# A change to a kernel

A Trainium2 kernel in raw Bass. Each change is traced through the code before it is run; then its result is given, and at the end why.

## The inputs

From the reference program:

~~~python
D_MODEL = 1024
BATCH = 1
SEQ = 128
DEPTH = 2
DEC_BATCH = 1
DEC_SEQ = 256
PAST_LEN = 128
GRID_W = 64
N_MIXERS = 2
N_LAYERS_A = (DEPTH + 1) // 2
N_LAYERS_B = DEPTH // 2
HD_A = 64
H_A = D_MODEL // (2 * HD_A)
H_B = 16
HD_B = D_MODEL // H_B
NA_KH = 8
NA_KW = 16
ROPE_BASE = 10000.0
N_GROUPS = 4
EXP_PER_GROUP = 8
N_EXPERTS = N_GROUPS * EXP_PER_GROUP
TOP_K = 2
D_EXPERT = 512
MOE_BLOCK = 128
Q_BLOCK = 128
LN_EPS = 1e-5
DEEPNORM_ALPHA = (2.0 * DEPTH) ** 0.25
DEEPNORM_BETA = (8.0 * DEPTH) ** -0.25
kernel_name = 'hybrid_diffattn_natten_hmoe_prefix_step'
_drawn_inputs = setup_inputs
def setup_inputs(seed: int = 0) -> dict:
    key = jax.random.key(seed)
    ks = jax.random.split(key, 26)
    f32 = jnp.float32
    D = D_MODEL
    def nrm(k, shape, scale):
        return jax.random.normal(k, shape, f32) * scale
    return {
        'x_prompt': nrm(ks[0], (BATCH, SEQ, D), 1.0),
        'x_sample': nrm(ks[1], (DEC_BATCH, DEC_SEQ, D), 1.0),
        'cache_a_k': nrm(ks[2], (DEC_BATCH, N_LAYERS_A, PAST_LEN, 2 * H_A, HD_A), 1.0),
        'cache_a_v': nrm(ks[3], (DEC_BATCH, N_LAYERS_A, PAST_LEN, H_A, 2 * HD_A), 1.0),
        'cache_b_k': nrm(ks[4], (DEC_BATCH, N_LAYERS_B, PAST_LEN, H_B, HD_B), 1.0),
        'cache_b_v': nrm(ks[5], (DEC_BATCH, N_LAYERS_B, PAST_LEN, H_B, HD_B), 1.0),
        'c': nrm(ks[6], (DEC_BATCH, D), 1.0),
        'c_ctx': nrm(ks[7], (D,), 1.0),
        'w_ada': nrm(ks[8], (DEPTH, D, 6 * D), 0.5 * D ** -0.5),
        'b_ada': nrm(ks[9], (DEPTH, 6 * D), 0.02),
        'ln_g': 1.0 + nrm(ks[10], (DEPTH, 2, D), 0.02),
        'ln_b': nrm(ks[11], (DEPTH, 2, D), 0.02),
        'w_qkv_a': nrm(ks[12], (N_LAYERS_A, D, 3 * D), D ** -0.5),
        'lam_a': nrm(ks[13], (N_LAYERS_A, 4, HD_A), 0.1),
        'subln_a': 1.0 + nrm(ks[14], (N_LAYERS_A, 2 * HD_A), 0.02),
        'w_o_a': nrm(ks[15], (N_LAYERS_A, D, D), DEEPNORM_BETA * D ** -0.5),
        'w_qkv_b': nrm(ks[16], (N_LAYERS_B, D, 3 * D), D ** -0.5),
        'rpb_b': nrm(ks[17], (N_LAYERS_B, H_B, 2 * NA_KH - 1, 2 * NA_KW - 1), 0.02),
        'w_o_b': nrm(ks[18], (N_LAYERS_B, D, D), DEEPNORM_BETA * D ** -0.5),
        'w_rg': nrm(ks[19], (DEPTH, D, N_GROUPS), D ** -0.5),
        'b_rg': nrm(ks[20], (DEPTH, N_GROUPS), 0.01),
        'w_re': nrm(ks[21], (DEPTH, D, N_EXPERTS), D ** -0.5),
        'b_re': nrm(ks[22], (DEPTH, N_EXPERTS), 0.01),
        'w_gate': nrm(ks[23], (DEPTH, N_EXPERTS, D, D_EXPERT), D ** -0.5),
        'w_up': nrm(ks[24], (DEPTH, N_EXPERTS, D, D_EXPERT), D ** -0.5),
        'w_down': nrm(ks[25], (DEPTH, N_EXPERTS, D_EXPERT, D), DEEPNORM_BETA * D_EXPERT ** -0.5),
    }
def setup_inputs(seed=0):
    import zlib
    import numpy as np
    out = dict(_drawn_inputs(seed))
    spreads = {}
    factors = {'cache_b_k': 6.238,
     'cache_b_v': 5.197,
     'lam_a': 8.0,
     'subln_a': 31.501,
     'rpb_b': 200.0,
     'b_rg': 54.463,
     'b_re': 64.0}
    for name, (base, spread) in spreads.items():
        noise = np.random.default_rng([zlib.crc32(name.encode()), seed]).standard_normal(out[name].shape)
        drawn = base * np.exp(spread * noise) if base else spread * noise
        out[name] = jnp.asarray(drawn.astype(out[name].dtype))
    for name, factor in factors.items():
        out[name] = (out[name] * factor).astype(out[name].dtype)
    return out
~~~

## The kernel

This version passes the check below. Parts that the changes do not touch are left out, as marked.

~~~python
from contextlib import ExitStack
import math
import numpy as np
import concourse.bass as bass
from concourse import mybir
P = 128
D = 1024
KD = D // P
NT = 3
LAYERS = 2
HEADS = 16
HD = 64
PAIRS = HEADS // 2
NE = 32
NG = 4
# ... lines 16 to 21 stand in the diff
W = 2 * FW
WD = D // G
# ... lines 24 to 30 stand in the diff
GRID_W = 64
NA_KH, NA_KW = 8, 16
ROWS = 256 // GRID_W
BM = 6
# ... lines 35 to 39 left out
WO_N = 4
BIG = 1e30
F32 = mybir.dt.float32
F32R = mybir.dt.float32r
I32 = mybir.dt.int32
ACT = mybir.ActivationFunctionType
# ... lines 46 to 58 stand in the diff
    c[p, C_ID + p] = 1.0
    c[:, C_POS:C_POS + P] = p[None, :] % BLK
    c[:, C_TRI:C_TRI + P] = p[:, None] < p[None, :]
    c[:, C_ONE:C_ONE + P] = 1.0
    c[:, C_IOTA:C_IOTA + P] = p[None, :]
    c[:, C_TOK:C_TOK + NT] = p[:, None] + P * np.arange(NT)[None, :]
    t = np.arange(256)
    pos = np.stack([t // GRID_W, t % GRID_W], -1).astype(np.float32)
    quarter = HD // 4
    inv = (np.float32(10000.0) ** (-np.arange(quarter, dtype=np.float32) / np.float32(quarter))).astype(np.float32)
    ang = (pos[:, :, None] * inv).reshape(2, P, 32)
    for i in range(2):
        c[:, C_ROPE + i * 64:C_ROPE + i * 64 + 32] = np.cos(ang[i])
        c[:, C_ROPE + i * 64 + 32:C_ROPE + i * 64 + 64] = np.sin(ang[i])
    q, k = p[:, None] % 64, np.arange(GRID_W)[None, :]
# ... lines 74 to 80 stand in the diff
    return c
def backbone_kernel(nc, x_prompt, x_sample, cache_a_k, cache_a_v, cache_b_k, cache_b_v, c, c_ctx,
                    w_ada, b_ada, ln_g, ln_b, w_qkv_a, lam_a, subln_a, w_o_a, w_qkv_b, rpb_b, w_o_b,
                    w_rg, b_rg, w_re, b_re, w_gate, w_up, w_down, consts,
                    y_prompt, y_sample, new_a_k, new_a_v, new_b_k, new_b_v):
    ctx = ExitStack()
    with ctx:
        def sb(name, shape, dt=F32):
            return ctx.enter_context(nc.sbuf_tensor(name, shape, dt))
        def overlay(tensors):
            with ExitStack() as s:
                return [s.enter_context(nc.sbuf_tensor(n, shape, dt)) for n, shape, dt in tensors]
        def sem(name):
            return ctx.enter_context(nc.semaphore(name))
        def sem2(name):
            return [sem(f"{name}_{l}") for l in range(LAYERS)]
        cst = sb("cst", [P, C_ZERO])
        x = sb("x", [P, NT, D])
        modb = sb("modb", [P, 4, D])
# ... lines 100 to 122 left out
        gatew = sb("gatew", [P, 2, NT])
        sloti = sb("sloti", [P, 2 * NT], I32)
        rowi = sb("rowi", [P, NBX], I32)
        idy = sb("idy", [P, 1], I32)
# ... lines 127 to 133 stand in the diff
            ("qkv", [P, NT, 3 * D], F32), ("hT", [P, KD, NT * P], F32), ("qT", [P, KD, NT * P], F32),
            ("kT", [P, KD, 4 * P], F32), ("kctx", [P, D], F32), ("vctx", [P, D], F32), ("o", [P, NT, D], F32)])
        sb("large_region", [P, 2 * RING * CH])
        rope, t1 = overlay([("rope", [P, 4, 512], F32), ("t1", [P, D], F32)])
        (btab,) = overlay([("btab", [P, HEADS * BM * GRID_W], F32)])
        yo, xs, xg, sg, hp, hm, _, mst, mbias = overlay([
            ("yo", [P, WD], F32), ("xs", [P, KD, BLK], F32), ("xg", [P, WD], F32),
            ("sg", [P, FW], F32), ("hp", [P, FW], F32), ("hm", [P, G, BLK], F32),
            ("small_gap", [P, 3136 - (WD + KD * BLK + WD + 3 * FW)], F32), ("mst", [P, 2, 512], F32),
            ("mbias", [G, 2, 512], F32)])
# ... lines 144 to 146 left out
        probT = [hTf[:, 768 * (2 + i):768 * (3 + i)].rearrange("p (h n) -> p h n", h=2) for i in range(2)]
        oT = qT
# ... lines 149 to 154 stand in the diff
            return ps_t[:, 1024 * t:1024 * (t + 1)]
        ident = cst[:, C_ID:C_ID + P]
        ones = cst[:, C_ONE:C_ONE + P]
        tri = cst[:, C_TRI:C_TRI + P]
        mdram = nc.dram_tensor("mdram", (LAYERS, 2, 6 * D), F32).ap()
        xmod = nc.dram_tensor("xmod", (NT * P, D), F32).ap()
        ybuf = nc.dram_tensor("ybuf", (TOPK * NT * P + BLK, D), F32).ap()
        bpad = nc.dram_tensor("bpad", (2, HEADS * BM, BREP, P), F32).ap()
        ld_small = sem("ld_small")
        ld_x, ld_wr, cond_zero, lnc_ld = sem("ld_x"), sem("ld_wr"), sem("cond_zero"), sem("lnc_ld")
        st_land = [sem(f"st_land{i}") for i in range(RING)]
        st_free = sem("st_free")
        cond_rdy = sem("cond_rdy")
        mt_ps, mt_rdy, hp_act, hp_dve = sem("mt_ps"), sem("mt_rdy"), sem("hp_act"), sem("hp_dve")
        mbias_ld = sem("mbias_ld")
        mblk_saved = [sem(f"mblk_saved{i}") for i in range(2)]
        mblk_ev = sem("mblk_ev")
        mod_ld, mod_used, lnb_ld = sem("mod_ld"), sem("mod_used"), sem("lnb_ld")
# ... lines 173 to 179 stand in the diff
        qkv_done, qkv_ev = sem2("qkv_done"), sem2("qkv_ev")
        wo_done = sem2("wo_done")
        roped = sem("roped")
        qk_ps, qT_ev, kT_ev = sem2("qk_ps"), sem2("qT_ev"), sem2("kT_ev")
        sc_done, negm_rdy, exp_done, comb_done = sem2("sc_done"), sem2("negm_rdy"), sem2("exp_done"), sem2("comb_done")
        pT_done, pT_ev, pv_done, o_ev, o_rdy = sem2("pT_done"), sem2("pT_ev"), sem2("pv_done"), sem2("o_ev"), sem2("o_rdy")
# ... lines 186 to 192 stand in the diff
        idx_rdy, idy_rdy, gath = sem2("idx_rdy"), sem2("idy_rdy"), sem2("gath")
        xs_rdy, hp_rdy, ht_done, sg_rdy, hm_rdy = sem2("xs_rdy"), sem2("hp_rdy"), sem2("ht_done"), sem2("sg_rdy"), sem2("hm_rdy")
        yo_rdy, y_wr = sem2("yo_rdy"), sem2("y_wr")
        pool_steps, sp_steps = sem("pool_steps"), sem("sp_steps")
        sq_done, sq_rdy, hn_rdy = sem("sq_done"), sem("sq_rdy"), sem("hn_rdy")
        yg_ld = [[sem(f"yg_ld{l}_{t}") for t in range(NT)] for l in range(LAYERS)]
        x_rdy, y_half, nmr_rdy = sem2("x_rdy"), sem2("y_half"), sem("nmr_rdy")
        h_last, y_out = sem("h_last"), sem("y_out")
# ... lines 201 to 203 left out
        QKV_B = ADA1 + KD
        WO0.append(QKV_B + 12)
        MOE0 = [QKV_B, WO0[1] + WO_N]
# ... lines 207 to 218 left out
        def waves_of(c):
            first, count = (2 * c, 2) if c < 8 else (4 * c - 16, 4)
# ... lines 221 to 226 left out
        def wait_chunk(eng, n):
            eng.wait_ge(st_land[n % RING], 16 * (n // RING + 1))
        def table(eng, col, lo, hi):
            return eng.value_load(tabi[0:1, bass.ds(col, 1)] if not isinstance(col, int) else tabi[0:1, col:col + 1],
                                  min_val=lo, max_val=hi)
        def wait_apart(eng, step, s, value):
            eng.wait_ge(s, value)
            eng.sem_inc(step, 1)
        def taken(l, s, start):
            return (gu_used[l], start * 2 + (s // 2 + 1)) if s < GU else (dn_used[l], start * 2 + (s - GU + 1))
# ... lines 237 to 240 left out
        def _(sp):
            def load_ada(i, k):
                n = ada_chunk(i, k)
                lo = (i % 3) * CH
                sp.wait_ge(st_free, n + 1)
# ... lines 246 to 248 left out
                sp.dma_start(raw[:, n % RING, :], w_ada[i // 3].rearrange("(p k) n -> p k n", k=KD)[:, k, lo:lo + CH])\
                    .then_inc(st_land[n % RING], 16)
            for k in range(KD):
                load_ada(0, k)
            for l in range(LAYERS):
                wq = w_qkv[l].rearrange("a (k p) n -> p (a k) n", k=KD)
                for cidx in range(12):
                    n = qkv_chunk(l, cidx)
# ... lines 257 to 263 stand in the diff
                        for i, k in waves_of(cidx):
                            load_ada(i, k)
                wo = w_o[l].rearrange("a (p k) n -> p (a k) n", k=KD)
                for c in range(WO_N):
                    n = WO0[l] + c
                    sp.wait_ge(st_free, n + 1)
                    sp.dma_start(raw[:, n % RING, :].rearrange("p (k n) -> p k n", k=2),
                                 wo[:, 2 * c:2 * c + 2, :]).then_inc(st_land[n % RING], 16)
# ... lines 272 to 290 stand in the diff
                            dst = dst.rearrange("p a (k n) -> p (a k) n", k=4)
                        else:
                            src = w_down[l, bass.ds(e, 1)]
                            src = src.rearrange("a (c m p) n -> p (a c) m n", c=2, m=2)[:, s - GU, :, :]
                            dst = dst.rearrange("p a (m n) -> p (a m) n", m=2)
                        sp.dma_start(dst, src).then_inc(moe_land[l][s], 16)
                sp.wait_ge(sel_rdy[l], 1)
# ... lines 298 to 314 stand in the diff
                                 ybuf[0:2 * NT * P, :].rearrange("(s t p) d -> p t s d", s=TOPK, p=P)[:, t])\
                        .then_inc(yg_ld[l][t], 16)
            for t in range(NT):
                sp.wait_ge(x_rdy[1], t + 1)
                dst = y_prompt[0] if t == 0 else y_sample[0, (t - 1) * P:t * P, :]
                sp.dma_start(dst, x[:, t, :]).then_inc(y_out, 16)
            sp.wait_ge(y_out, 16 * NT)
        @block.gpsimd
        def _(pool):
# ... lines 324 to 333 left out
            def load_mod(l, stage):
                for cnd in range(2):
                    for i, vec in enumerate((3 * stage + 1, 3 * stage)):
                        pool.dma_start(modb[:, 2 * cnd + i, :], rows(l, cnd, vec)).then_inc(mod_ld, 16)
            def load_gates(l, stage):
                dst = modb if stage else lnb
                for cnd in range(2):
                    pool.dma_start(dst[:, cnd, :], rows(l, cnd, 3 * stage + 2)).then_inc(lnb_ld, 16)
            def load_affine(l, stage):
                dst = modb if stage else lnb
                for i, w in enumerate((ln_g, ln_b)):
                    pool.dma_start(dst[:, 2 + i, :], w[l, stage:stage + 1, :].to_broadcast([P, D])).then_inc(lnb_ld, 16)
            def chain(ins):
                pool.drain()
                return ins
            for l in range(LAYERS):
                ck, cv = ((cache_a_k, cache_a_v), (cache_b_k, cache_b_v))[l]
                if l == 0:
                    pool.wait_ge(st_free, RING + KD)
                pool.dma_start(kctx[:, :], ck[0, 0].rearrange("t h d -> t (h d)")).then_inc(ctx_ld[l], 16)
                pool.dma_start(vctx[:, :], cv[0, 0].rearrange("t h d -> t (h d)")).then_inc(ctx_ld[l], 16)
                if l == 1:
# ... lines 356 to 359 left out
                    for hf in range(2):
                        for qh in range(BREP):
# ... lines 362 to 364 left out
                            pool.dma_start(btab[q0:q0 + 8, :].rearrange("p (a n) -> p a n", n=GRID_W), src)                                .then_inc(bias_ld, 16)
# ... lines 366 to 374 left out
                def head_norm(q):
                    t, half = q // 2, q % 2
# ... lines 377 to 396 left out
                    pool.sem_inc(hn_rdy, 1)
# ... lines 398 to 403 left out
                for t in range(NT):
                    pool.wait_ge(xm_rdy[l], t + 1)
                    pool.dma_start(xmod[t * P:(t + 1) * P, :], o[:, t, :]).then_inc(xmod_w[l], 16)
# ... lines 407 to 410 left out
                pool.wait_ge(tok_rdy[l], 1)
                pool.wait_ge(tab_rdy[l], 1)
                n_blk = table(pool, T_NBLK, 24, NB)
                pool.wait_ge(xmod_w[l], 16 * NT)
                pool.wait_ge(out_done, 32 * (l + 1))
                def gather(b):
                    later = not isinstance(b, int)
                    pool.tensor_copy(idx[:, :], toki[:, bass.ds(b, 1)] if later else toki[:, b:b + 1])\
# ... lines 419 to 425 stand in the diff
                    pool.tensor_copy(idy[:, :], rowi[:, bass.ds(b, 1)] if not isinstance(b, int) else rowi[:, b:b + 1])\
                        .then_inc(idy_rdy[l], 1)
# ... lines 428 to 434 stand in the diff
                gather(0)
                next_gather(0)
                next_gather(1)
                store(0)
                with pool.Fori(1, n_blk) as b:
# ... lines 440 to 443 left out
                wait_apart(pool, pool_steps, gath[l], n_blk * 16 + 32)
                wait_apart(pool, pool_steps, y_wr[l], n_blk * 16)
# ... lines 446 to 449 left out
        def _(act):
            small = 0
            def load(dst, src):
                nonlocal small
                act.dma_start(dst, src).then_inc(ld_small, 16)
# ... lines 455 to 461 stand in the diff
            act.wait_ge(cond_zero, 1)
            act.activation(cond[:, :, 0:2].rearrange("p k c -> p c k"), condr[:, :, :], ACT.Silu).then_inc(cond_rdy, 1)
            load(lamb[:, :], lam_a.rearrange("a f d -> a (f d)").to_broadcast([P, 4 * HD]))
            for r in range(P // 16):
                load(subc[16 * r:16 * (r + 1), :], subln_a[0].rearrange("(b k) -> b k", k=KD))
            def take_ada(i):
                act.wait_ge(st_free, RING + ada_chunk(i, KD - 1) + 1)
# ... lines 469 to 472 left out
                act.activation(mst[:, i % 2, :], ps[:, ADA_BANK[i], :], ACT.Copy).then_inc(mblk_ev, 1)
# ... lines 474 to 479 left out
                if i == 3:
                    for r, w in enumerate((ln_g, ln_b)):
                        act.dma_start(mst[2 + r:2 * BLK:BLK, 1, :], w[0, 1].rearrange("(j n) -> j n", j=2)).then_inc(lnc_ld, 16)
# ... lines 483 to 487 left out
            for k in range(KD):
                act.activation(hT[:, k, P:3 * P].rearrange("p (t n) -> p t n", t=2),
                               ps_t[:, 1024:3072].rearrange("p (t k n) -> p k t n", t=2, k=KD)[:, k],
                               ACT.Identity, bias=modT[:, 0, 1, k:k + 1], scale=modT[:, 1, 1, k:k + 1]).then_inc(hp_act, 1)
            def load_wr(dst, src):
                act.dma_start(dst, src).then_inc(ld_wr, 16)
# ... lines 494 to 503 left out
            def take_transposed(dst, done, ready, tiles=range(NT)):
                for t in tiles:
                    act.wait_ge(done, t + 1)
                    act.activation(dst[:, :, t * P:(t + 1) * P], tile_ps(t).rearrange("p (k n) -> p k n", k=KD),
                                   ACT.Copy).then_inc(ready, 1)
            for l in range(LAYERS):
# ... lines 510 to 514 left out
                for g in range(3):
                    for t in range(NT):
                        if t < NT - 1:
                            act.wait_ge(qkv_done[l], 2 * g + t + 1)
                        else:
                            act.wait_ge(st_free, RING + qkv_chunk(l, 4 * g + 3) + 1)
                        act.activation(qkv[:, t, g * D:(g + 1) * D], tile_ps(t), ACT.Copy).then_inc(qkv_ev[l], 1)
# ... lines 522 to 525 left out
                for j in range(PAIRS):
                    act.wait_ge(qk_ps[l], 2 * j + 1)
                    act.activation(qT[:, j, :], ps[:, 4 + 2 * (j % 2), 0:NT * P], ACT.Copy, scale=SCALE).then_inc(qT_ev[l], 1)
# ... lines 529 to 539 left out
                def take_pT(u):
# ... lines 541 to 544 left out
                    if l == 0:
                        act.activation(probT[u % 2][:, 0, 0:n], ps[:, 4 + u % 2, 0:n], ACT.Copy).then_inc(pT_ev[l], 1)
                    else:
                        act.activation(probT[u % 2][:, :, 0:n], ps[:, 4:6, 0:n], ACT.Copy).then_inc(pT_ev[l], 1)
                def square(q):
# ... lines 550 to 552 left out
                    act.activation(t1[:, 0:512], ps[:, 6 + q % 2, :], ACT.Square, scale=P ** -0.5).then_inc(sq_done, 1)
# ... lines 554 to 571 left out
                act.wait_ge(tab_rdy[l], 1)
                n_blk = table(act, T_NBLK, 24, NB)
                def body(b):
                    act.wait_ge(gu_used[l], read_up(b))
                    act.activation(sg[:, :], ps[:, 1, 0:FW], ACT.Silu).then_inc(sg_rdy[l], 1)
                    act.wait_ge(ht_done[l], b + 1)
                    act.activation(hm[:, :, :], ps[:, 3, 0:P].rearrange("p (j n) -> p j n", j=G), ACT.Copy)\
                        .then_inc(hm_rdy[l], 1)
# ... lines 580 to 588 stand in the diff
                        act.activation(x[:, t, :], x[:, t, :], ACT.Identity, bias=nmr[:, t:t + 1], scale=rstd[:, t:t + 1])\
                            .then_inc(h_rdy[1], 1)
        @block.tensor
        def _(pe):
            mm = nc.tensor.matmul
            pe.sem_inc(st_free, RING)
            for l in range(LAYERS):
                pe.sem_inc(gu_used[l], 2)
                pe.sem_inc(dn_used[l], 2)
# ... lines 598 to 621 left out
            def project(lhs, nk, k0, slot, last, tile_done):
                for kk in range(nk):
                    k = k0 + kk
                    for t in range(NT):
                        for hf in range(2):
                            ins = mm(ps[:, 2 * t + hf, :], lhs[:, k, t * P:(t + 1) * P],
                                     raw[:, slot, kk * D + hf * 512:kk * D + (hf + 1) * 512],
                                     start=(k == 0), stop=(k == KD - 1))
                        if tile_done is not None and last and kk == nk - 1 and t < NT - 1:
                            ins.then_inc(tile_done, 1)
# ... lines 632 to 639 stand in the diff
                ada_wave(0, k)
            def turn_mod(i, bank):
# ... lines 642 to 646 left out
            for l in range(LAYERS):
# ... lines 648 to 696 left out
                def scores(u):
# ... lines 698 to 705 left out
                    if biased:
                        m0 = (2 - 2 * (t - 1)) * GRID_W
                        for h in range(2):
                            at = (2 * j + h) * BM * GRID_W + m0
# ... lines 710 to 778 left out
                if l == 0:
                    pe.wait_ge(ld_wr, 16 * LAYERS * (2 * G * G + 2))
# ... lines 781 to 801 left out
                for t in range(NT):
                    ins = mm(ps[0:NE, 5, 0:1], a_all[:, t, :], ones[:, 0:1], start=(t == 0), stop=(t == NT - 1))
# ... lines 804 to 806 left out
                mm(ps[0:NE, 4, 0:2], rt[0:NE, 1440:1440 + NE], rt[0:NE, 600:602], start=True, stop=True)
                mm(ps[:, 4, 2:3], ones[0:NE, :], rt[0:NE, 601:602], start=True, stop=True)
                mm(ps[:, 3, 0:NE], rt[0:NE, 640:768], rt[0:NE, 1440:1440 + NE], start=True, stop=True).then_inc(rt_pe[l], 1)
                waves(7, 8)
# ... lines 811 to 817 stand in the diff
                if l == 0:
                    pe.wait_ge(mblk_ev, 6)
                for i in range(2 * NT):
                    ins = mm(ps[:, 1, 0:NBX], rt[:, 2400 + i * P:2400 + (i + 1) * P],
                             rt[:, 3200 + i * NBX:3200 + (i + 1) * NBX], start=(i == 0), stop=(i == 2 * NT - 1))
# ... lines 823 to 829 stand in the diff
                        for s in (2 * half, 2 * half + 1):
                            pe.wait_ge(moe_land[l][s], landed)
                        w = ring[:, slot + 2 * half:slot + 2 * half + 2, :]
                        for kk in range(4):
                            k = 4 * half + kk
                            for j in range(G):
                                at = kk * DE + j * FW
                                ins = mm(ps[j * BLK:(j + 1) * BLK, 1, 0:W].rearrange("p (a n) -> p a n", a=2), xs[:, k, :],
                                         w[:, :, at:at + FW], start=(k == 0), stop=(k == KD - 1))
                        ins.then_inc(gu_used[l], 1)
                def transpose_h(b):
                    pe.wait_ge(hp_rdy[l], b + 1)
                    nc.tensor.transpose(ps[:, 3, 0:P], hp[:, :], ident).then_inc(ht_done[l], 1)
                def down(b, slot, landed):
                    pe.wait_ge(hm_rdy[l], b + 1)
                    pe.wait_ge(yo_rdy[l], b + 1)
                    for c in range(2):
                        pe.wait_ge(moe_land[l][GU + c], landed)
                        for q in range(2):
                            for j in range(G):
                                ins = mm(ps[j * BLK:(j + 1) * BLK, 5, 0:WD], hm[:, 2 * c + q, :],
# ... lines 851 to 866 stand in the diff
            def chain(ins):
                dve.drain()
                return ins
            v.memset(cond[:, :, :], 0.0).then_inc(cond_zero, 1)
            for l in range(LAYERS):
                dve.sem_inc(yo_rdy[l], 1)
            def take_mod(bank):
# ... lines 874 to 876 left out
                dve.drain()
            def take_h(t, k):
                c = min(t, 1)
                v.tensor_scalar(hT[:, k, t * P:(t + 1) * P], tile_ps(t)[:, k * P:(k + 1) * P], modT[:, 1, c, k:k + 1],
# ... lines 881 to 886 stand in the diff
            dve.wait_ge(ld_small, 16 * (1 + P // 16))
            lv = lamb[:, :].rearrange("p (a b d) -> p a b d", a=2, b=2)
# ... lines 889 to 892 left out
            chain(v.tensor_tensor(lam[:, 0:1], lam[:, 2:3], lam[:, 3:4], ALU.subtract))
# ... lines 894 to 911 left out
            def layer_norm_rows(l):
                dve.wait_ge(lnb_ld, 64 * (2 * l + 1))
                for t in range(NT):
# ... lines 915 to 917 left out
                    else:
                        dve.wait_ge(st_free, RING + MOE0[l] - (KD if l == 0 else 0))
# ... lines 920 to 923 left out
                    dve.drain()
# ... lines 925 to 933 left out
                    dve.drain()
                    scale_rows(t, lnb)
                dve.sem_inc(mod_used, 1)
# ... lines 937 to 939 left out
            def spread(l, lo, hi):
                chain(v.tensor_scalar(var[:, lo:hi], mv[:, lo:hi, 1], EPS, None, ALU.add))
# ... lines 942 to 952 stand in the diff
                dve.drain()
                chain(v.bn_aggr(mv[:, t, :], st[:, :, :].rearrange("p a b -> p (a b)")))
            def finish(t):
                chain(v.scalar_tensor_tensor(t1[:, :], x[:, t, :], mv[:, t, 0:1], modb[:, 2, :], ALU.subtract, ALU.mult))
                v.scalar_tensor_tensor(x[:, t, :], t1[:, :], rstd[:, t:t + 1], modb[:, 3, :], ALU.mult, ALU.add)\
                    .then_inc(x_rdy[1], 1)
                dve.drain()
            for l in range(LAYERS):
                if l == 0:
                    for g in range(2):
                        dve.wait_ge(qkv_ev[l], 3 * (g + 1))
                        for t in range(1, NT):
# ... lines 965 to 979 left out
                            dve.drain()
# ... lines 981 to 1005 left out
                def add_squares(q):
                    dve.wait_ge(sq_done, q + 1)
                    v.tensor_reduce(sqs[:, q % 2, :], t1[:, 0:512].rearrange("p (h d) -> p h d", d=P), AX, ALU.add)                        .then_inc(sq_rdy, 1)
                def take_o(q):
                    t, half = q // 2, q % 2
                    n = HEADS // 4 if l == 0 else HEADS // 2
                    if l == 0:
                        scale = hrs[:, q % 2, :]
# ... lines 1014 to 1020 left out
                    else:
                        dve.wait_ge(pv_done[l], 4 * (q + 1))
                        scale = rsum[:, 0:n]
# ... lines 1024 to 1028 left out
                    dve.drain()
                    dve.sem_inc(o_ev[l], 1)
                    if half:
                        dve.sem_inc(o_rdy[l], 1)
# ... lines 1033 to 1070 left out
                iota = cst[:, C_IOTA:C_IOTA + P]
# ... lines 1072 to 1086 left out
                def one_row(a, n):
                    return rt[0:1, a:a + n]
# ... lines 1089 to 1094 left out
                best, picked, seen = one_row(1290, 1), one_row(1292, 2), one_row(1340, NE)
                dve.wait_ge(lg_rdy[l], 1)
                dve.wait_ge(ld_wr, 16 * LAYERS * (2 * G * G + 2))
                chain(v.tensor_tensor(lg[:, 0], ps[:, 7, 0:36], br[:, l, :], ALU.add))
                first_of(lg[0:1, 0, 0:NG], NG, best, one_row(1291, 1))
                chain(v.tensor_scalar(one_row(1336, NG), iota[0:1, 0:NG], one_row(1291, 1), BIG, ALU.is_equal, ALU.mult))
                chain(v.scalar_tensor_tensor(seen.rearrange("p (g n) -> p g n", g=NG),
                                             one_row(1336, NG).unsqueeze(2).to_broadcast([1, NG, EPG]), -BIG,
                                             lg[0:1, 0, NG:].rearrange("p (g n) -> p g n", g=NG), ALU.add, ALU.add))
                first_of(seen, NE, best, picked[:, 0:1])
# ... lines 1105 to 1111 stand in the diff
                v.tensor_tensor(one_row(1400, NE), one_row(1400, NE), iota[0:1, 0:NE], ALU.add).then_inc(key_rdy[l], 1)
                dve.drain()
                dve.wait_ge(rt_pe[l], 1)
# ... lines 1115 to 1118 left out
                v.tensor_tensor(rx[:, :, 0:NG], gl, b3(col(0, NT), NG), ALU.subtract)
# ... lines 1120 to 1128 left out
                v.tensor_tensor(rx[:, :, NG], col(6, NT), col(3, NT), ALU.subtract).then_inc(rt_dve[l], 1)
# ... lines 1130 to 1140 left out
                dve.drain()
                dve.sem_inc(rt_dve[l], 1)
# ... lines 1143 to 1147 left out
                dve.drain()
                dve.sem_inc(rt_dve[l], 1)
# ... lines 1150 to 1163 left out
                for k in range(TOPK):
                    v.tensor_scalar(rowf.rearrange("p (t k) -> p t k", k=TOPK)[:, :, k], cst[:, C_TOK:C_TOK + NT],
                                    1.0 + k * NT * P, None, ALU.add)
                dve.drain()
                for i in range(2 * NT):
                    v.tensor_scalar(col(2400 + i * P, P), cst[:, C_POS:C_POS + P], sf[:, 6 + i:7 + i], None, ALU.is_equal)
                    v.tensor_scalar(col(3200 + i * NBX, NBX), iota[:, 0:NBX], sf[:, i:i + 1],
# ... lines 1171 to 1188 stand in the diff
                chain(v.tensor_scalar(empty, val, 0.0, None, ALU.is_lt))
                chain(v.tensor_scalar(half, empty, cst[:, C_SPARE:C_SPARE + 1], None, ALU.mult))
                chain(v.tensor_tensor(half, half, val, ALU.add))
# ... lines 1192 to 1197 stand in the diff
                chain(v.tensor_reduce(col(9, NT), rx[:, :, 0:NG], AX, ALU.add))
                chain(v.tensor_scalar(col(12, NT), rx[:, :, NG], 1.0, None, ALU.add))
# ... lines 1200 to 1205 stand in the diff
                    later = not isinstance(b, int)
                    dve.wait_ge(gath[l], b * 16 + 16)
                    if not (not later and b == 0):
                        dve.wait_ge(gu_used[l], b * 2 + 2)
                    v.transpose(xs[:, :, :].rearrange("p k n -> p (k n)"), xg[:, :]).then_inc(xs_rdy[l], 1)
                def hidden(b):
                    dve.wait_ge(sg_rdy[l], b + 1)
                    v.tensor_tensor(hp[:, :], sg[:, :], ps[:, 1, FW:W], ALU.mult).then_inc(hp_rdy[l], 1)
                def take_y(b):
                    dve.wait_ge(dn_used[l], b * 2 + 4)
                    if not (isinstance(b, int) and b == 0):
                        dve.wait_ge(y_wr[l], b * 16)
                    v.tensor_copy(yo[:, :], ps[:, 5, 0:WD]).then_inc(yo_rdy[l], 1)
# ... lines 1219 to 1221 left out
                    take_y(b)
                take_x(0)
# ... lines 1224 to 1229 stand in the diff
                if l == 0:
                    v.scalar_tensor_tensor(nmr[:, 0:2], mv[:, 0:2, 0], -1.0, rstd[:, 0:2], ALU.mult, ALU.mult)\
# ... lines 1232 to 1234 left out
                    v.tensor_scalar(x[:, 2, :], x[:, 2, :], mv[:, 2, 0:1], rstd[:, 2:3], ALU.subtract, ALU.mult)\
# ... lines 1236 to 1240 left out
                    for t in range(NT):
                        scale_rows(t, modb)
                        dve.sem_inc(x_rdy[l], 1)
# ... lines 1244 to 1274 left out
~~~

## The check

Each version is built for the chip and then run in the instruction-level simulator with its race detector on. The run must end, and the outputs must be finite and agree with the reference within bounds. A version can fail by a data race, a semaphore race, a deadlock, NaN or inf, wrong values, a read of memory that it has not written, or a refusal by the build. The simulator fills memory that was never written with NaN and refuses most reads of bytes that still belong to an earlier tile.

## Change 1, to the kernel above

~~~diff
--- before.py
+++ after.py
@@ -16,6 +16,7 @@
 EPG = NE // NG
 DE = 512
 TOPK = 2
+BUFS = 3
 G = 4
 BLK = P // G
 FW = DE // G
@@ -24,7 +25,7 @@
 NB = (NT * P * TOPK + NE * (BLK - 1)) // BLK
 NBX = NB + 2
 RING = 6
-HALVES = 2
+BASE = (RING, 0, 2 * RING)
 GU, DN = 4, 2
 POOL_CHUNKS = (3, 5)
 CH = 2048
@@ -46,13 +47,14 @@
 ALU = mybir.AluOpType
 AX = mybir.AxisListType.X
 NTHR = NT * P // BLK
-C_ID, C_POS, C_TRI, C_ONE, C_IOTA, C_TOK, C_ROPE, C_WIN, C_THR, C_SPARE, C_PIECE, C_SEL, C_ZERO = np.cumsum(
-    [0, P, P, P, P, P, NT, 2 * 2 * 32, GRID_W, NTHR, 1, 1, P]).tolist()
+N_CUM = NE + BUFS
+C_ID, C_POS, C_TRI, C_ONE, C_IOTA, C_TOK, C_ROPE, C_WIN, C_BASE, C_THR, C_SPARE, C_SKIP, C_PIECE, C_SEL, C_ZERO = np.cumsum(
+    [0, P, P, P, P, P, NT, 2 * 2 * 32, GRID_W, N_CUM, NTHR, 1, 1, 1, P]).tolist()
 C_N = C_ZERO + P
-N_CUM = NE + 2
 T_LIST, T_CUM = 0, NE
-T_NACT = T_CUM + N_CUM
-T_NBLK, T_NLD, T_PRE, T_N = (T_NACT + i for i in (1, 2, 3, 5))
+T_NBLK = T_CUM + N_CUM
+T_TRIP, T_NLD, T_NALL, T_PRE, T_BASE = (T_NBLK + i for i in (1, 2, 3, 4, 6))
+T_N = T_BASE + N_CUM
 def constants():
     c = np.zeros((P, C_N), np.float32)
     p = np.arange(P)
@@ -74,7 +76,9 @@
     start = np.clip(q - NA_KW // 2, 0, GRID_W - NA_KW)
     c[:, C_WIN:C_WIN + GRID_W] = np.where((k >= start) & (k < start + NA_KW), 0.0, -BIG)
     c[:, C_THR:C_THR + NTHR] = BLK * np.arange(NTHR)[None, :]
+    c[:, C_BASE:C_BASE + N_CUM] = np.array(BASE)[np.arange(N_CUM) % BUFS][None, :]
     c[:, C_SPARE] = TOPK * NT * P + 1 + p % BLK
+    c[:, C_SKIP] = 2.0 * NT * P * (p % BLK)
     c[:, C_PIECE] = p // BLK
     for j in range(G):
         c[j, C_SEL + j * BLK:C_SEL + j * BLK + 2] = 1.0
@@ -127,7 +131,7 @@
         toki = sb("toki", [P, NBX], I32)
         idx = sb("idx", [P, 1], I32)
         tabi = sb("tabi", [1, T_N], I32)
-        (ring,) = overlay([("ring", [P, 2 * RING, CH], F32)])
+        (ring,) = overlay([("ring", [P, BUFS * RING, CH], F32)])
         raw = ring[:, 0:RING, :]
         sb("raw_region", [P, RING * CH])
         qkv, hT, qT, kT, kctx, vctx, o = overlay([
@@ -149,6 +153,7 @@
         lnb = kT[:, :, :].rearrange("p k n -> p (k n)").rearrange("p (v d) -> p v d", v=4)
         rt = kT[:, :, :].rearrange("p k n -> p (k n)")
         ypair = qkv[:, :, :].rearrange("p t n -> p (t n)").rearrange("p (s d) -> p s d", d=D)
+        ysum = ypair[:, 2 * NT:3 * NT, :]
         ps_t = ctx.enter_context(nc.psum_tensor("ps", [P, 8 * 512], F32))
         ps = ps_t[:, :].rearrange("p (b n) -> p b n", b=8)
         def tile_ps(t):
@@ -173,7 +178,7 @@
         lam_rdy = sem("lam_rdy")
         pad_zero, pad_done = sem("pad_zero"), sem("pad_done")
         bias_ld, bias_rdy = sem("bias_ld"), sem("bias_rdy")
-        ld_cond, ld_cst = sem("ld_cond"), sem("ld_cst")
+        ld_cond = sem("ld_cond")
         out_done = sem("out_done")
         ctx_ld = sem2("ctx_ld")
         h_rdy, hT_ps, hT_rdy = sem2("h_rdy"), sem2("hT_ps"), sem2("hT_rdy")
@@ -186,7 +191,7 @@
         oT_ps, oT_rdy = sem2("oT_ps"), sem2("oT_rdy")
         xm_rdy, xmod_w, xT_ps, xT_rdy = sem2("xm_rdy"), sem2("xmod_w"), sem2("xT_ps"), sem2("xT_rdy")
         rt_pe, rt_dve, rt_act = sem2("rt_pe"), sem2("rt_dve"), sem2("rt_act")
-        tab_rdy, tok_rdy = sem2("tab_rdy"), sem2("tok_rdy")
+        tab_rdy, tok_rdy, rt_free = sem2("tab_rdy"), sem2("tok_rdy"), sem2("rt_free")
         lg_rdy, sel_rdy, key_rdy, key_ps = sem2("lg_rdy"), sem2("sel_rdy"), sem2("key_rdy"), sem2("key_ps")
         moe_land = [[sem(f"moe_land{l}_{i}") for i in range(RING)] for l in range(LAYERS)]
         gu_used, dn_used = sem2("gu_used"), sem2("dn_used")
@@ -257,7 +262,7 @@
                     g, ck = cidx // 4, cidx % 4
                     sp.wait_ge(st_free, n + 1)
                     if l and cidx < RING:
-                        wait_apart(sp, sp_steps, *taken(0, n % RING, n_blk))
+                        wait_apart(sp, sp_steps, *taken(0, n % RING, n_all))
                     sp.dma_start(raw[:, n % RING, :].rearrange("p (k n) -> p k n", k=2),
                                  wq[:, 2 * ck:2 * ck + 2, g * D:(g + 1) * D]).then_inc(st_land[n % RING], 16)
                     if l == 0:
@@ -272,19 +277,18 @@
                 if l == 0:
                     for k in range(KD):
                         load_ada(5, k)
-                def load(i, e, freed):
-                    base = ((i + 1) % HALVES) * RING
+                def load(i, e, base, freed):
                     landed = i * 16
                     for s in range(RING):
-                        if isinstance(i, int):
-                            last = MOE0[l] - 1 - (MOE0[l] - 1 - s) % RING if i else MOE0[l] - 1 - (KD if l == 0 else 0)
+                        if freed is None:
+                            last = MOE0[l] - 1 - (MOE0[l] - 1 - s) % RING if i == 1 else MOE0[l] - 1 - (KD if l == 0 else 0)
                             sp.wait_ge(st_free, RING + last + 1)
                             if i:
                                 sp.wait_ge(moe_land[l][s], landed)
                         else:
                             wait_apart(sp, sp_steps, *taken(l, s, freed))
                             sp.wait_ge(moe_land[l][s], landed)
-                        dst = ring[:, base + s:base + s + 1, :] if isinstance(i, int) else ring[:, bass.ds(base + s, 1), :]
+                        dst = ring[:, base + s:base + s + 1, :] if isinstance(base, int) else ring[:, bass.ds(base + s, 1), :]
                         if s < GU:
                             src = (w_gate, w_up)[s % 2][l, bass.ds(e, 1)]
                             src = src.rearrange("a (p k) n -> p (a k) n", k=KD)[:, 4 * (s // 2):4 * (s // 2) + 4, :]
@@ -298,17 +302,22 @@
                 picks = [table(sp, T_PRE + i, 0, NE - 1) for i in range(2)]
                 sp.wait_ge(out_done, 32 * (l + 1))
                 for i in range(2):
-                    load(i, picks[i], None)
+                    load(i, picks[i], BASE[i], None)
                 sp.wait_ge(tab_rdy[l], 1)
-                n_load = table(sp, T_NLD, 3, NE)
+                n_load = table(sp, T_NLD, BUFS + 1, NE)
                 n_blk = table(sp, T_NBLK, 24, NB)
-                with sp.Fori(2, n_load) as i:
-                    load(i, table(sp, T_LIST + i, 0, NE - 1), table(sp, T_CUM + i, 0, NB))
+                n_all = table(sp, T_NALL, 24, NB + BUFS - 1)
+                sp.wait_ge(xmod_w[l], 16 * NT)
+                sp.wait_ge(rt_free[l], 1)
+                load(2, table(sp, T_LIST + 2, 0, NE - 1), BASE[2], None)
+                with sp.Fori(BUFS, n_load) as i:
+                    load(i, table(sp, T_LIST + i, 0, NE - 1), table(sp, T_BASE + i, 0, 2 * RING),
+                         table(sp, T_CUM - 1 + i, 0, NB))
                 landed = n_load * 16
                 for s in range(RING):
                     wait_apart(sp, sp_steps, moe_land[l][s], landed)
                 for s in range(RING):
-                    sp.sem_inc(moe_land[l][s], 16)
+                    sp.sem_inc(moe_land[l][s], 16 * (BUFS - 1))
                 wait_apart(sp, sp_steps, y_wr[l], n_blk * 16)
                 for t in range(NT):
                     sp.dma_start(ypair[:, 2 * t:2 * t + 2, :],
@@ -419,7 +428,8 @@
                         .then_inc(idx_rdy[l], 1)
                     wait_apart(pool, pool_steps, idx_rdy[l], b + 1)
                     pool.indirect_dma_start(out=xg[:, :], out_offset=None, in_=xmod.rearrange("r (j w) -> (r j) w", j=G),
-                                            in_offset=bass.IndirectOffsetOnAxis(ap=idx[:, 0:1], axis=0))\
+                                            in_offset=bass.IndirectOffsetOnAxis(ap=idx[:, 0:1], axis=0),
+                                            bounds_check=G * NT * P - 1, oob_is_err=False)\
                         .then_inc(gath[l], 16)
                 def store(b):
                     wait_apart(pool, pool_steps, yo_rdy[l], b + 2)
@@ -428,7 +438,8 @@
                     wait_apart(pool, pool_steps, idy_rdy[l], b + 1)
                     pool.indirect_dma_start(out=ybuf.rearrange("r (j w) -> (r j) w", j=G),
                                             out_offset=bass.IndirectOffsetOnAxis(ap=idy[:, 0:1], axis=0),
-                                            in_=yo[:, :], in_offset=None).then_inc(y_wr[l], 16)
+                                            in_=yo[:, :], in_offset=None,
+                                            bounds_check=G * (TOPK * NT * P + 1) - 1, oob_is_err=False).then_inc(y_wr[l], 16)
                 def next_gather(b):
                     pool.wait_ge(xs_rdy[l], b + 1)
                     gather(b + 1)
@@ -455,7 +466,7 @@
                 small += 16
             act.dma_start(condr[:, 0, :], c_ctx.rearrange("(p k) -> p k", k=KD)).then_inc(ld_cond, 16)
             act.dma_start(condr[:, 1, :], c[0].rearrange("(p k) -> p k", k=KD)).then_inc(ld_cond, 16)
-            act.dma_start(cst[:, :], consts[:, 0:C_ZERO]).then_inc(ld_cst, 16)
+            act.dma_start(cst[:, :], consts[:, 0:C_ZERO]).then_inc(ld_x, 16)
             act.dma_start(x[:, 0, :], x_prompt[0]).then_inc(ld_x, 16)
             act.dma_start(x[:, 1:3, :], x_sample[0].rearrange("(t p) d -> p t d", p=P)).then_inc(ld_x, 16)
             act.wait_ge(ld_cond, 32)
@@ -580,9 +591,10 @@
                 body(0)
                 with act.Fori(1, n_blk) as b:
                     body(b)
+                act.sem_inc(hm_rdy[l], BUFS - 1)
                 for t in range(NT):
                     act.wait_ge(yg_ld[l][t], 16)
-                    act.activation(o[:, t, :], ypair[:, 2 * t, :], ACT.Copy, scale=gatew[:, 0, t:t + 1]).then_inc(y_half[l], 1)
+                    act.activation(ysum[:, t, :], ypair[:, 2 * t, :], ACT.Copy, scale=gatew[:, 0, t:t + 1]).then_inc(y_half[l], 1)
                 if l == 0:
                     act.wait_ge(nmr_rdy, 1)
                     for t in range(2):
@@ -632,8 +644,7 @@
                 ins.then_inc(st_free, 1)
             for k in range(KD):
                 if k == KD // 2 + 1:
-                    pe.wait_ge(ld_cst, 16)
-                    pe.wait_ge(ld_x, 32)
+                    pe.wait_ge(ld_x, 48)
                     for t in range(NT):
                         for b in range(KD):
                             nc.tensor.transpose(tile_ps(t)[:, b * P:(b + 1) * P], by_run(x[:, t, :], b), ident)
@@ -811,7 +822,6 @@
                 pe.wait_ge(rt_dve[l], 4)
                 mm(ps[0:1, 2, T_LIST:T_LIST + NE], cst[0:NE, C_TOK:C_TOK + 1], rt[0:NE, 800:832], start=True, stop=True)
                 mm(ps[0:1, 2, T_CUM:T_CUM + N_CUM], rt[0:NE, 600:601], rt[0:NE, 2304:2304 + N_CUM], start=True, stop=True)
-                mm(ps[0:1, 2, T_NACT:T_NACT + 1], rt[0:NE, 601:602], ones[0:NE, 0:1], start=True, stop=True)
                 mm(ps[0:1, 2, T_NBLK:T_NBLK + 1], rt[0:NE, 600:601], ones[0:NE, 0:1], start=True, stop=True)\
                     .then_inc(rt_pe[l], 1)
                 pe.wait_ge(rt_dve[l], 5)
@@ -823,7 +833,7 @@
                 ins.then_inc(rt_pe[l], 1)
                 pe.wait_ge(tab_rdy[l], 1)
                 pe.wait_ge(tok_rdy[l], 1)
-                n_act = table(pe, T_NACT, 2, NE)
+                n_trip = table(pe, T_TRIP, 1, (NE + BUFS) // BUFS)
                 def gate_up(b, slot, landed):
                     pe.wait_ge(xs_rdy[l], b + 1)
                     for half in range(2):
@@ -851,16 +861,16 @@
                                          ring[:, slot + GU + c, q * D + j * WD:q * D + (j + 1) * WD],
                                          start=(c + q == 0), stop=(c + q == 2))
                         ins.then_inc(dn_used[l], 1)
-                with pe.Fori(0, n_act // HALVES) as pair:
-                    for half in range(HALVES):
-                        at = pair * HALVES + half
+                with pe.Fori(0, n_trip) as trip:
+                    for turn in range(BUFS):
+                        at = trip * BUFS + turn
                         landed = at * 16 + 16
                         first = table(pe, T_CUM + 1 + at, 0, NB)
-                        end = table(pe, T_CUM + 2 + at, 1, NB)
+                        end = table(pe, T_CUM + 2 + at, 1, NB + BUFS - 1)
                         with pe.Fori(first, end) as b:
-                            gate_up(b, (1 - half) * RING, landed)
+                            gate_up(b, BASE[turn], landed)
                             transpose_h(b)
-                            down(b, (1 - half) * RING, landed)
+                            down(b, BASE[turn], landed)
         @block.vector
         def _(dve):
             v = nc.vector
@@ -881,6 +891,7 @@
                                 modT[:, 0, c, k:k + 1], ALU.mult, ALU.add).then_inc(hp_dve, 1)
             dve.wait_ge(mt_ps, 1)
             take_mod(7)
+            v.tensor_copy(tabi[:, T_BASE:T_N], cst[0:1, C_BASE:C_BASE + N_CUM])
             dve.sem_inc(mt_rdy, 1)
             for k in range(KD):
                 take_h(0, k)
@@ -942,11 +953,11 @@
                 rsqrt(rstd[:, lo:hi], var[:, lo:hi], newt[:, lo:hi], newt[:, 4 + lo:4 + hi])
             def take_experts(l, t):
                 dve.wait_ge(y_half[l], t + 1)
-                chain(v.scalar_tensor_tensor(o[:, t, :], ypair[:, 2 * t + 1, :], gatew[:, 1, t:t + 1], o[:, t, :],
+                chain(v.scalar_tensor_tensor(ysum[:, t, :], ypair[:, 2 * t + 1, :], gatew[:, 1, t:t + 1], ysum[:, t, :],
                                              ALU.mult, ALU.add))
                 if t == 0:
                     dve.wait_ge(lnb_ld, 64 * (2 * l + 1) + 32)
-                chain(v.tensor_tensor(t1[:, :], o[:, t, :], modb[:, 0 if t == 0 else 1, :], ALU.mult))
+                chain(v.tensor_tensor(t1[:, :], ysum[:, t, :], modb[:, 0 if t == 0 else 1, :], ALU.mult))
                 chain(v.scalar_tensor_tensor(x[:, t, :], x[:, t, :], ALPHA, t1[:, :], ALU.mult, ALU.add))
                 for i in range(2):
                     v.bn_stats(st[:, i, :], x[:, t, i * 512:(i + 1) * 512])
@@ -1105,7 +1116,7 @@
                 chain(v.tensor_scalar(one_row(1400, NE), iota[0:1, 0:NE], picked[:, 0:1], -2 * BIG, ALU.is_equal, ALU.mult))
                 chain(v.tensor_tensor(seen, seen, one_row(1400, NE), ALU.add))
                 first_of(seen, NE, best, picked[:, 1:2])
-                v.tensor_copy(tabi[:, T_PRE:T_N], picked).then_inc(sel_rdy[l], 1)
+                v.tensor_copy(tabi[:, T_PRE:T_BASE], picked).then_inc(sel_rdy[l], 1)
                 v.tensor_scalar(one_row(1400, NE), iota[0:1, 0:NE], picked[:, 0:1], -200.0, ALU.is_equal, ALU.mult)
                 chain(v.tensor_scalar(seen, iota[0:1, 0:NE], picked[:, 1:2], -100.0, ALU.is_equal, ALU.mult))
                 chain(v.tensor_tensor(one_row(1400, NE), one_row(1400, NE), seen, ALU.add))
@@ -1171,18 +1182,25 @@
                                     rowf[:, i:i + 1], ALU.is_equal, ALU.mult)
                 dve.drain()
                 dve.sem_inc(rt_dve[l], 1)
-                odd, more, di = one_row(2045, 1), one_row(2046, 1), one_row(2044, 1).bitcast(I32)
-                v.tensor_scalar(more, ps[0:1, 4, 2:3], 1.0, None, ALU.add)
-                chain(v.tensor_copy(di, ps[0:1, 4, 2:3]))
-                chain(v.tensor_single_scalar(di, di, 1, op=ALU.bitwise_and))
-                chain(v.tensor_copy(odd, di))
-                chain(v.tensor_scalar(one_row(1500, N_CUM), iota[0:1, 0:N_CUM], more, odd, ALU.is_gt, ALU.mult))
+                count, trips, spare, more = (one_row(a, 1) for a in (2045, 2046, 2047, 2048))
+                di = one_row(2044, 1).bitcast(I32)
+                v.tensor_copy(count, ps[0:1, 4, 2:3])
+                chain(v.tensor_scalar(di, ps[0:1, 4, 2:3], BUFS - 1.0, 43.0, ALU.add, ALU.mult))
+                v.tensor_scalar(more, count, 1.0, None, ALU.add)
+                chain(v.tensor_single_scalar(di, di, 7, op=ALU.arith_shift_right))
+                chain(v.tensor_copy(trips, di))
+                chain(v.scalar_tensor_tensor(spare, trips, float(BUFS), count, ALU.mult, ALU.subtract))
+                chain(v.tensor_scalar(one_row(1500, N_CUM), iota[0:1, 0:N_CUM], more, 0.0, ALU.subtract, ALU.max))
+                chain(v.tensor_scalar(one_row(1500, N_CUM), one_row(1500, N_CUM), spare, None, ALU.min))
+                v.tensor_copy(tabi[:, T_TRIP:T_NLD], trips)
+                v.tensor_scalar(tabi[:, T_NLD:T_NALL], count, BUFS + 1.0, None, ALU.max)
                 dve.wait_ge(rt_pe[l], 4)
                 v.tensor_copy(tabi[:, 0:T_CUM], ps[0:1, 2, 0:T_CUM])
-                v.tensor_tensor(tabi[:, T_CUM:T_NACT], ps[0:1, 2, T_CUM:T_NACT], one_row(1500, N_CUM), ALU.add)
-                v.tensor_scalar(tabi[:, T_NACT:T_NLD], ps[0:1, 2, T_NACT:T_NLD], odd, None, ALU.add)
-                chain(v.tensor_scalar(tabi[:, T_NLD:T_PRE], ps[0:1, 2, T_NACT:T_NBLK], 3.0, None, ALU.max))
+                v.tensor_tensor(tabi[:, T_CUM:T_NBLK], ps[0:1, 2, T_CUM:T_NBLK], one_row(1500, N_CUM), ALU.add)
+                v.tensor_copy(tabi[:, T_NBLK:T_TRIP], ps[0:1, 2, T_NBLK:T_TRIP])
+                chain(v.tensor_scalar(tabi[:, T_NALL:T_PRE], ps[0:1, 2, T_NBLK:T_TRIP], spare, None, ALU.add))
                 dve.sem_inc(tab_rdy[l], 1)
+                chain(v.memset(xg[:, :], 0.0))
                 dve.wait_ge(rt_pe[l], 5)
                 val, empty, half = (rt[:, 3600 + i * NBX:3600 + (i + 1) * NBX] for i in range(3))
                 chain(v.tensor_scalar(val, ps[:, 1, 0:NBX], -1.0, None, ALU.add))
@@ -1192,6 +1210,7 @@
                 chain(v.tensor_scalar(rowi[:, :], half, float(G), cst[:, C_PIECE:C_PIECE + 1], ALU.mult, ALU.add))
                 chain(v.tensor_scalar(half, val, float(NT * P), float(NT * P), ALU.is_ge, ALU.mult))
                 chain(v.tensor_tensor(val, val, half, ALU.subtract))
+                chain(v.scalar_tensor_tensor(val, empty, cst[:, C_SKIP:C_SKIP + 1], val, ALU.mult, ALU.add))
                 chain(v.tensor_scalar(val, val, 0.0, float(G), ALU.max, ALU.mult))
                 v.tensor_scalar(toki[:, :], val, cst[:, C_PIECE:C_PIECE + 1], None, ALU.add).then_inc(tok_rdy[l], 1)
                 dve.wait_ge(rt_act[l], 1)
@@ -1200,6 +1219,7 @@
                 chain(v.tensor_tensor(col(9, NT), col(9, NT), col(12, NT), ALU.mult))
                 chain(v.reciprocal(gatew[:, 0, :], col(9, NT)))
                 chain(v.tensor_tensor(gatew[:, 1, :], gatew[:, 0, :], rx[:, :, NG], ALU.mult))
+                dve.sem_inc(rt_free[l], 1)
                 dve.wait_ge(tab_rdy[l], 1)
                 n_blk = table(dve, T_NBLK, 24, NB)
                 def take_x(b):
@@ -1224,6 +1244,9 @@
                 body(0)
                 with dve.Fori(1, n_blk) as b:
                     body(b)
+                dve.sem_inc(xs_rdy[l], BUFS - 2)
+                dve.sem_inc(hp_rdy[l], BUFS - 1)
+                dve.sem_inc(yo_rdy[l], BUFS - 2)
                 take_experts(l, 0)
                 take_experts(l, 1)
                 spread(l, 0, 2)
~~~

### Trace

**Step 1. The hunks in order.**
- Constants: `BUFS = 3` and `BASE = (RING, 0, 2 * RING)` = (6, 0, 12). `N_CUM` = 35. New tables are `T_TRIP`, `T_NALL` and `T_BASE`; new constants are `C_BASE` and `C_SKIP`.
- `ring` grows from 12 to 18 chunks. `ysum` is `ypair` rows 6..8.
- `ld_cst` is folded into `ld_x`, and `rt_free` is new.
- SP: layer 1 reuse of `raw` waits on `n_all`. Expert 2 gets its own load into base 12. The loop starts at 3, frees by `T_CUM - 1 + i`, and `moe_land` gets +32 at the end.
- Pool: both indirect DMAs get bounds.
- ACT: `hm_rdy` +2 after the loop, and `ysum` replaces `o`.
- PE: `ld_x` 48, the `T_NACT` matmul is gone, and each trip has three turns.
- DVE: `T_BASE` copy, `ysum`, new trip/spare arithmetic, `xg` memset, skip indices, `rt_free`, and tail increments of `xs_rdy` 1, `hp_rdy` 2, `yo_rdy` 1.

**Step 2. Where does the ring lie?** A chunk is 2048 * 4 = 8192 B. `raw_region` is 49152 B and `large_region` 98304 B, together 147456 B = 18 * 8192, so the overlay stays inside reserved space. From 49152, `qkv` ends at 86016, `hT` at 98304, `qT` at 110592, `kT` at 126976, `kctx` at 131072, `vctx` at 135168 and `o` at 147456. Base 6 covers `qkv` and `hT`. Base 12 covers `qT`, `kT` (so `rt` and `lnb`), `kctx`, `vctx` and `o`.

**Step 3. Does the load of expert 2 overwrite live data?** It waits `xmod_w[l]` 48, the DMA reads of `o`. It also waits `rt_free[l]`, incremented after the chained last use of `rx` for `gatew`. DVE had already waited `rt_pe` 5 and `rt_act` 1. `sp.wait_ge(st_free, RING + last + 1)` places it after the projection that reads `oT`. With i = 2, `landed` is 32, matching two earlier loads. This start is covered.

**Step 4. Table arithmetic.** The expert count is data dependent. For count 32, (32 + 2) * 43 = 1462, shifted right by 7 gives 11 trips, and `spare` = 33 - 32 = 1. For 31, 1419 >> 7 = 11 and spare = 2; for 30, 1376 >> 7 = 10 and spare = 0. The cumulative addend is min(max(iota - count - 1, 0), spare). At position 32 of a count of 32, `first` uses index 33 (addend 0) and `end` uses index 34 (addend 1), one filler block. The largest index is 34, within `N_CUM` 35. `n_all` = n_blk + spare.

**Step 5. Freed counts.** Expert 3 reuses base 6 after expert 0. The end of expert 0 is index 2, and `T_CUM - 1 + 3` is index 2. For a middle trip, expert 16 has turn 1 and waits index 15, which is the end of expert 13. The lag of three is right. `T_BASE` of 3 is 6 and of 4 is 0, matching PE's turns. `landed` for expert 3 is 48, after three loads.

**Step 6. Can the filler block finish?** Pool's gathers run to index n_blk + 1, and DVE must supply `xs_rdy` n_blk + 1 for the last one. With the tail, `xs_rdy` ends at n_blk + 2 and `yo_rdy` at 1 + n_blk + 1. `hp_rdy` and `hm_rdy` end at n_blk + 2. Two fillers need exactly those values. `moe_land` gets 32 more, enough for `landed` at two further positions. No deadlock shows.

**Step 7. New gather and store indices.** An empty slot has val = -1 and adds 768 * (p % 32): 767 at p % 32 = 1 gives row 767, out of 384 rows, so it is dropped. At p % 32 = 0 it clamps to row 0. Dropped rows in `xg` keep zeros or earlier finite data, because `chain(v.memset(xg[:, :], 0.0))` precedes `tok_rdy`. On the store side, 768 + p % 32 passes only for row 768. No NaN is seen.

**Step 8. What do fillers read, and who writes it next?** Fillers occupy the last turns. Spare 1 uses base 12; spare 2 uses bases 0 and 12. Base 0 is protected by `taken(0, n % RING, n_all)`. Base 6 is never a filler, so `ypair` and `ysum` (chunks 6 to 10) are clear, and moving the sum away from `o` removes a write to base 12. What of the other base 12 tensors? `gate_up` half 1 reads chunks 14 and 15, and chunk 15 is bytes 122880..131072, which contains all of `kctx`. `down` reads chunks 16 and 17, and chunk 16 contains `vctx`.

**Step 9. Order against layer 1's context load.** Near the end of layer 0 Pool has `wait_apart(pool, pool_steps, y_wr[l], n_blk * 16)`, and at l = 1 it issues `pool.dma_start(kctx[:, :], ...)` and the `vctx` load. Only l = 0 has a printed `st_free` wait. `y_wr` counts the real blocks; the last real store needs `down(n_blk - 1)` and `take_y`, not the filler. PE issues filler `gate_up(n_blk)` after `down(n_blk - 1)`, and its `down` after DVE's tail increment. Nothing printed orders its reads of chunks 15 and 16 before the two DMAs. A few Pool lines between are left out, but they are unchanged and could know no filler count. Before the change the ring ended at byte 98304, below `kctx`. This is an unordered read and write of the same SBUF bytes.

**Step 10. Does it need a particular count?** Any count not divisible by 3 gives spare 1 or 2, and both use base 12. With 768 assignments and moderate biases over 32 experts, 32 active is likely, giving spare 1. Two layers divide the risk, but only layer 0's filler meets `kctx`.

**Step 11. The tail increments.** `act.sem_inc(hm_rdy[l], BUFS - 1)` follows an activation that itself increments `hm_rdy`, with no drain. The Trainium skill's PSUM page says that a sequencer's increment can fire while the engine instruction is in flight. Then `down(n_blk - 1)`, waiting for n_blk, can pass at n_blk + 1 with `hm` unwritten. `dve.sem_inc(yo_rdy[l], BUFS - 2)` after `take_y` has the same form: the last store waits n_blk + 1 and can be met while `yo` is being copied. Elsewhere the DVE code drains before `sem_inc`. This is a second fault, if the simulator models such an increment as early; it may be named as either race.

**Step 12. Remaining places.** `ld_x` 48 covers three DMAs including `cst`. The `tabi` base copy on DVE comes after `mt_rdy`'s producers and long before the drained `tab_rdy`. The later `picked` copy stops at `T_BASE`, so bases survive. DVE shift and fp32 operands look like forms already used.

**Step 13. Weighing.** The table, the slots and the first load of base 12 hold. The filler's read of chunks 15 and 16 against layer 1's `kctx`/`vctx` DMAs has no closing line and exists whenever the count is not a multiple of 3. The undrained increments are met earlier in time but depend on how `sem_inc` is modelled. The forecast is a data race, with a semaphore race as runner-up.

Verdict before the run: it fails with a data race (chance of passing: 24 in 100).

### Result

The version failed with a semaphore race.

~~~text
SemaphoreRace: PE (I-3036) waits for semaphore $232 hm_rdy_0 >= 37, which can be met by Activation (I-1680) (incremented it to 37) and also by Activation (I-1683) (incremented it to 39): on hardware the wait may pass after either.
~~~

## Trying a fix

Step 11 found it: I-1680 is the last block's `hm` copy, raising `hm_rdy_0` to 37; I-1683 is the undrained tail `act.sem_inc`, raising it to 39. A drain must separate them, on DVE's tail too. Step 9's missing wait on the fillers is mended on Pool.

~~~diff
--- before.py
+++ after.py
@@ -421,4 +421,5 @@
                 pool.wait_ge(tab_rdy[l], 1)
                 n_blk = table(pool, T_NBLK, 24, NB)
+                n_all = table(pool, T_NALL, 24, NB + BUFS - 1)
                 pool.wait_ge(xmod_w[l], 16 * NT)
                 pool.wait_ge(out_done, 32 * (l + 1))
@@ -455,4 +456,5 @@
                 wait_apart(pool, pool_steps, gath[l], n_blk * 16 + 32)
                 wait_apart(pool, pool_steps, y_wr[l], n_blk * 16)
+                wait_apart(pool, pool_steps, dn_used[l], n_all * 2 + 2)
                 if l == 0:
                     pool.wait_ge(x_rdy[0], NT)
@@ -592,4 +594,5 @@
                 with act.Fori(1, n_blk) as b:
                     body(b)
+                act.drain()
                 act.sem_inc(hm_rdy[l], BUFS - 1)
                 for t in range(NT):
@@ -1245,4 +1248,5 @@
                 with dve.Fori(1, n_blk) as b:
                     body(b)
+                dve.drain()
                 dve.sem_inc(xs_rdy[l], BUFS - 2)
                 dve.sem_inc(hp_rdy[l], BUFS - 1)
~~~

The drains put each tail increment after the increments that the waits counted. `dn_used` starts at 2 and gains 2 per block, so `n_all * 2 + 2` is its final value, reached after PE's last filler read. The fillers need nothing that Pool does later, so no deadlock is expected. The remaining risks are another unordered access to base 12 or the small tiles behind left-out lines, and wrong values from the new tables, which the first run did not reach. Chance of passing: 77 in 100.

The patched version passed the check.

The pass confirms the drains, which cure the fault; the patched version was not run on a chip. "A drain must separate them" is too strong: an increment ordered after PE's wait would do. In the first run PE had already read `T_TRIP`, one of layer 0's "new tables", since it reached the wait of block 36; the comparison with the reference was not reached. "Step 9's missing wait" guesses at left-out Pool lines. Pool's wait was not tested alone; it orders layer 0's fillers before layer 1's `kctx` and `vctx` loads, and it guards nothing printed after layer 1.

## Why change 1 failed

The message applies this rule: an increment that a wait did not count is safe when it is ordered after the wait or after the counted increments, and it races when it is ordered after neither and the wait can also be met by it in place of a counted one. In the printed code before the change, no increment of `hm_rdy` followed ACT's last `body(b)`, and only the activations raised it. The Trainium skill's PSUM page gives the hardware reason; a chip could compute with stale `hm`, though that was not run.

The trace in hindsight. Step 11 found the cause. Step 13 then ranked it second because it "depend[s] on how `sem_inc` is modelled". That assumed the check needs the early arrival to be simulated, while the message reports a wait that different increments can meet. Step 11 also says that elsewhere the DVE code drains before `sem_inc`; the change's own copy into `tabi[:, T_BASE:T_N]` stands undrained before `dve.sem_inc(mt_rdy, 1)`, though that copy does not itself increment `mt_rdy`. The unguarded increment and PE's wait of `b + 1` showed the fault in print, for any count, and before layer 1 begins.

Step 10 called a nonzero spare likely without deriving the expert count; the message gives 37 blocks, not that count. The race that step 9 forecast, filler reads against the `kctx` and `vctx` loads, was reported in neither run. The first stopped on another fault, and the patched version has Pool's wait on `dn_used[l]`, which orders those accesses. Whether the left-out Pool lines ordered them already is not shown, so step 9's flat "This is an unordered read and write" went beyond the printed code: a line need not know the filler count to order them. Step 11's `yo_rdy` fault is absent from the patched version because of the drain.

To carry over. When a change adds an increment to a semaphore, check each wait that does not count it: if the wait can also be met by that increment in place of a counted one, the increment must be ordered after that wait, or after the increments that the wait counts. A bare `sem_inc` behind an engine instruction that also increments the semaphore has neither order by its place in the program; a drain between them gives the second. A count that ends right does not prove the order of the increments.
